# A change to a kernel

A Trainium2 kernel in Tile for eight cores. Each change is traced through the code before it is run; then its result is given, and at the end why.

## The inputs

From the reference program:

~~~python
D_MODEL = 1024
BATCH = 1
SEQ = 1024
DEPTH = 1
CTX_LEN = 256
GRID_W = 64
EPS = 1e-6
N_MOD = 6
MLA_HEADS = 8
Q_LORA = 256
KV_LORA = 128
QK_NOPE = 128
QK_ROPE = 64
V_DIM = 128
ROPE_THETA = 10000.0
ATTN_SCALE = (QK_NOPE + QK_ROPE) ** -0.5
Q_BLOCK = 128
D_INNER = 2 * D_MODEL
SSD_HEADDIM = 64
SSD_HEADS = D_INNER // SSD_HEADDIM
SSD_GROUPS = 4
HEADS_PER_GROUP = SSD_HEADS // SSD_GROUPS
D_STATE = 128
CONV_W = 5
CONV_DIM = D_INNER + 2 * SSD_GROUPS * D_STATE
CHUNK = 128
D_FF = -(-8 * D_MODEL // (3 * 256)) * 256
IN_SIZES = (Q_LORA, KV_LORA, QK_ROPE, D_INNER, CONV_DIM, 2 * SSD_HEADS, 2 * D_MODEL)
D_IN_PROJ = sum(IN_SIZES)
kernel_name = "hybrid_mla_ssd_dit_layer"
_first_inputs = setup_float32
_narrow_inputs = setup_float32
~~~

The reference program's inputs, by name, type and shape, before any split over the cores:

~~~text
x: bfloat16 [1, 1024, 1024]
c: bfloat16 [1, 1024]
ctx: bfloat16 [1, 256, 1024]
c_ctx: bfloat16 [1024]
w_ada: bfloat16 [1, 1024, 6144]
b_ada: bfloat16 [1, 6144]
w_norm_mix: bfloat16 [1, 1024]
w_in: bfloat16 [1, 1024, 7680]
w_q_norm: bfloat16 [1, 256]
w_uq: bfloat16 [1, 256, 1536]
w_kv_norm: bfloat16 [1, 128]
w_ukv: bfloat16 [1, 128, 2048]
conv_w: bfloat16 [1, 5, 3072]
conv_b: bfloat16 [1, 3072]
dt_bias: bfloat16 [1, 2, 32]
a_log: bfloat16 [1, 2, 32]
d_skip: bfloat16 [1, 32]
w_ssd_norm: bfloat16 [1, 2048]
w_o_mla: bfloat16 [1, 1024, 1024]
w_o_ssd: bfloat16 [1, 2048, 1024]
w_out: bfloat16 [1, 1024, 1024]
w_norm_ffn: bfloat16 [1, 1024]
w_ffn_in: bfloat16 [1, 1024, 5632]
w_ffn_down: bfloat16 [1, 2816, 1024]
w_norm_final: bfloat16 [1024]
~~~

## The kernel

This version passes the check below. Parts that the changes do not touch are left out, as marked.

~~~python
from contextlib import ExitStack
import numpy as np
import concourse.bass as bass
from concourse import mybir
F16 = mybir.dt.float16
BF = mybir.dt.bfloat16
F32 = mybir.dt.float32
AF = mybir.ActivationFunctionType
ALU = mybir.AluOpType
EPS = 1e-6
ASC = float(192 ** -0.5)
P = 128
def input_shard_spec():
    ax = ("core_a", "core_b", "hbm")
    return {
        "x": (None, ax, None),
        "ctx": (None, ax, None),
        "w_uq": (None, None, ax),
        "w_ukv": (None, None, ax),
    }
def _tables():
    t = np.arange(1024)
    freqs = 10000.0 ** (-np.arange(16) / 16.0)
    ang = np.concatenate([(t // 64)[:, None] * freqs, (t % 64)[:, None] * freqs], axis=1)
    cs, sn = np.cos(ang), np.sin(ang)
    rope_tok = np.concatenate([cs, sn], axis=1).astype(np.float32)
# ... lines 27 to 36 left out
    ii = np.arange(128)
    tri = np.zeros((128, 5, 128), np.float32)
    tri[:, 0] = np.eye(128)
    tri[:, 1] = ii[:, None] <= ii[None, :]
    tri[:, 2] = ii[:, None] >= ii[None, :]
    tri[:, 3] = ii[:, None] > ii[None, :]
    tri[:, 4] = ii[:, None] < ii[None, :]
    return rope_tok, rope_t, sel, tri
def kernel(tc, ins, outs):
    nc = tc.nc
# ... lines 47 to 51 left out
    tri_d = nc.inline_tensor(tri_np.astype(np.float16), name="trih")
    tri_f = nc.inline_tensor(tri_np[:, 0:3].copy(), name="trif")
    x, ctx = ins["x"][0], ins["ctx"][0]
    w_in = ins["w_in"][0].rearrange("(k p) c -> p k c", p=P)
    pid = nc.partition_id()
    V, S, G, T = nc.vector, nc.scalar, nc.gpsimd, nc.tensor
    chain = []
    def load(dst, src, depth=3):
        i = nc.sync.dma_start(out=dst, in_=src)
        if len(chain) >= depth:
            tc.add_manual_dep(i.ins, chain[-depth].ins.name,
                              mybir.DependencyInfo(mybir.DependencyClass.Sync, mybir.DependencyReason.DATA),
                              reason="throttle")
        chain.append(i)
        return i
    def after(i, j):
        tc.add_manual_dep(i.ins, j.ins.name,
                          mybir.DependencyInfo(mybir.DependencyClass.NoSync, mybir.DependencyReason.DATA),
                          reason="order")
        return i
    with tc.sbuf_pool(name="sb", bufs=1) as pool, tc.psum_pool(name="ps", bufs=1) as pp, ExitStack() as es:
        D = es.enter_context(tc.sbuf_pool(name="sbD", bufs=1))
        W = es.enter_context(tc.sbuf_pool(name="sbW", bufs=1))
        esM = ExitStack()
        B = esM.enter_context(tc.sbuf_pool(name="sbB", bufs=1))
        esA = ExitStack()
        A = esA.enter_context(tc.sbuf_pool(name="sbA", bufs=1))
        def mm():
            return pp.tile([P, 512], F32, name="mm", bufs=3)
        def tp(dt=F16):
            return pp.tile([P, 512 if dt == F32 else 1024], dt, name="tp", bufs=2)
        prA = A.tile([16, P], BF, name="prA")
        prB = A.tile([10, P], BF, name="prB")
        prD = A.tile([12, P], BF, name="prD")
        prC = A.tile([23, P], BF, name="prC")
        def row(v):
            return v.rearrange("(a p) -> a p", p=P)
        wa_d = ins["w_ada"][0].rearrange("(k p) c -> p k c", p=P)
        wada1 = A.tile([P, 8, 256], BF, name="wada1")
        wxb = A.tile([P, 8, 384], BF, name="wxb")
        xbc = A.tile([P, 1280], F16, name="xbc")
        hTc = A.tile([P, 8, 8, 32], F16, name="hTc")
        cdiag = A.tile([P, 15, P], F16, name="cdiag")
        uT = A.tile([P, 3, 1288], F16, name="uT", tag="wu")
        xo = pool.tile([P, 1024], BF, name="xo")
        xco = pool.tile([32, 1024], BF, name="xco")
        tri = pool.tile([P, 5, P], F16, name="tri")
# ... lines 99 to 102 left out
        nc.sync.dma_start(out=xo[:], in_=x)
        nc.sync.dma_start(out=tri[:], in_=tri_d[:])
        S.dma_start(out=prA[0:8], in_=row(ins["c"][0]))
        S.dma_start(out=prA[8:16], in_=row(ins["c_ctx"]))
# ... lines 107 to 110 left out
        nc.sync.dma_start(out=xco[:], in_=ctx)
        ident = tri[:, 0]
        identb = pool.tile([P, P], BF, name="identb")
        V.tensor_copy(identb[:], ident)
        hTg = [A.tile([P, 8, 4, 128], F16, name="hTg%d" % i) for i in range(2)]
        wm = A.tile([P, 8, 512], BF, name="wm", tag="wm", bufs=1)
        load(wm[:, 0:4, 0:448], w_in[:, 0:4, 0:448])
        load(wm[:, 4:8, 0:448], w_in[:, 4:8, 0:448])
        load(wm[:, :, 448:512], w_in[:, :, 5568:5632])
        load(wxb[:, :, 256:384], w_in[:, :, bass.ds(bc * 128 + 4544, 128)])
        ropo = A.tile([P, 64], F32, name="ropo")
        load(ropo[:], rope_tok_d[bass.ds(pid * 128, 128), :])
# ... lines 123 to 125 left out
        wfi = ins["w_ffn_in"][0].rearrange("(k p) c -> p k c", p=P)
        wfd = ins["w_ffn_down"][0].rearrange("(k p) c -> p k c", p=P)
        def ring(pl, n, a, b):
            t = pl.tile([P, 4096], BF, name="ring" + str(n), bufs=n)
            return t[:, 0:a * b].rearrange("p (a b) -> p a b", a=a)
        def ring_load(pl, n, src, a, b):
            t = ring(pl, n, a, b)
            load(t, src, depth=2)
            return t
        def rows4(w, j, pl, n):
            m = min(4, w.shape[1] - 4 * j)
            return ring_load(pl, n, w[:, 4 * j:4 * j + m], m, 1024)
        mod1s = pool.tile([P, 4], F32, name="mod1s")
        mod1a = pool.tile([P, 8, 4], F32, name="mod1a")
        mod2s = pool.tile([P, 8], F32, name="mod2s")
        mod2a = pool.tile([P, 8, 8], F32, name="mod2a")
        agb = []
        for n in (512, 512, 256):
            t = W.tile([P, 4096], F16, name="ring4", bufs=4)
            agb.append(t[:, 0:8 * n].rearrange("p (r f) -> p r f", r=8))
        ag_s = pool.tile([P, 576], F16, name="ag_s")
        ag = pool.tile([P, 8, 576], F16, name="ag", tag="ag", bufs=1)
        pa_s = pool.tile([P, 8, 128], F16, name="pa_s", tag="pas", bufs=1)
        pa = pool.tile([P, 8, 128], F16, name="pa")
        pb_s = pool.tile([P, 8, 258], BF, name="pb_s", tag="pbs", bufs=1)
        pb = pool.tile([P, 8, 258], BF, name="pb")
        with tc.collective(replica_groups=[list(range(8))],
                           shared_outs=[mod1a[:], mod2a[:], hTg[0][:], hTg[1][:], hTc[:], ag[:], pa[:], pb[:]] + agb, sems=11) as cc:
            def bcast(i, dst, src, **kw):
                inc = cc.remote_dma_broadcast_einops(dst, src, remote_sem=cc.sems[i], **kw)
                cc.wait_inc(cc.sems[i], inc, acquire=[dst])
            warm = A.tile([P, 2], F32, name="warm")
            V.memset(warm[:], 0.0)
            S.activation(warm[:, 0:1], warm[:, 1:2], AF.Silu)
            def columns(src, n, name):
                pt = tp(BF)
                T.transpose(pt[:, 0:n], src[:], identb[0:n, 0:n])
                t = pool.tile([P, n], F32, name=name)
                V.tensor_copy(t[:], pt[:, 0:n])
                return t
            pra = columns(prA, 16, "pra")
            csil = A.tile([P, 8, 2], F16, name="csil")
            S.activation(csil[:].rearrange("p k i -> p i k"), pra[:].rearrange("p (i k) -> p i k", i=2), AF.Silu)
            prb = columns(prB, 10, "prb")
            nhalf = pool.tile([P, 16], F32, name="nhalf")
            V.memset(nhalf[:], -0.5)
            def rstd_of(ss, n, dim, np_=P):
                r = pool.tile([P, 16], F32, name="rstd", bufs=4)
                V.tensor_scalar(r[:np_, 0:n], ss, 1.0 / dim, EPS, ALU.mult, ALU.add)
                G.tensor_tensor(out=r[:np_, 0:n], in0=r[:np_, 0:n], in1=nhalf[:np_, 0:n], op=ALU.pow)
                return r
            def sumsq(src, acc, eng, np_=P, w=1024):
                j = pool.tile([P, 1024], BF, name="junk_" + eng, bufs=1)
                if eng == "S":
                    return S.activation(j[:np_, 0:w], src, AF.Square, accum_out=acc)
                else:
                    return V.scalar_tensor_tensor(out=j[:np_, 0:w], in0=src, scalar=1.0, in1=src, op0=ALU.mult,
                                           op1=ALU.mult, accum_out=acc)
            ET = mybir.EngineType
            with tc.manual_schedule(engines={ET.Pool}):
                ss = pool.tile([P, 16], F32, name="ss")
                sumsq(xo[:, 0:512], ss[:, 0:1], "S", w=512)
                sumsq(xo[:, 512:1024], ss[:, 1:2], "V", w=512)
                V.tensor_tensor(out=ss[:, 2:3], in0=ss[:, 0:1], in1=ss[:, 1:2], op=ALU.add)
                ro = rstd_of(ss[:, 2:3], 1, 1024)
                def ada(w, bias, dst):
                    n = w.shape[2] // 128
                    mp = mm()
                    for j in range(n):
                        for k in range(8):
                            T.matmul(mp[:, 2 * j:2 * j + 2], lhsT=w[:, k, j * 128:(j + 1) * 128], rhs=csil[:, k],
                                     start=(k == 0), stop=(k == 7))
                    V.tensor_tensor(out=dst[:].rearrange("p (j i) -> p j i", i=2),
                                    in0=mp[:, 0:2 * n].rearrange("p (j i) -> p j i", i=2),
                                    in1=bias.unsqueeze(2).to_broadcast([P, n, 2]), op=ALU.add)
                ada(wada1, prb[:, 8:10], mod1s)
                xno = A.tile([P, 1024], F16, name="xno", tag="xa", bufs=1)
                V.tensor_scalar(xno[:], xo[:], ro[:, 0:1], None, ALU.mult)
                sumsq(xco[:], ss[0:32, 3:4], "S", 32)
                roc = rstd_of(ss[0:32, 3:4], 1, 1024, 32)
                xnc = A.tile([32, 1024], F16, name="xnc", tag="xb", bufs=1)
                V.tensor_scalar(xnc[:], xco[:], roc[0:32, 0:1], None, ALU.mult)
                bcast(0, mod1a[:], mod1s[:], repeat="R p f -> S p R f")
                pt = tp()
                for k in range(8):
                    T.transpose(pt[:, k * 128:(k + 1) * 128], xno[:, k * 128:(k + 1) * 128], ident)
                ptc = tp()
                for k in range(8):
                    T.transpose(ptc[:, k * 32:(k + 1) * 32], xnc[:, k * 128:(k + 1) * 128], tri[0:32, 0, 0:32])
                mod = mod1a[:].rearrange("p r (j i) -> p (r j) i", i=2)
                s1 = pool.tile([P, 2, 8], F32, name="s1")
                for i in range(2):
                    V.scalar_tensor_tensor(out=s1[:, i], in0=mod[:, 8:16, i], scalar=1.0, in1=prb[:, 0:8],
                                           op0=ALU.add, op1=ALU.mult)
                hTo = pool.tile([P, 8, 128], F16, name="hTo")
                hTco = A.tile([P, 8, 32], F16, name="hTco")
                for q in range(2):
                    for k in range(4 * q, 4 * q + 4):
                        if k % 2:
                            S.activation(hTo[:, k], pt[:, k * 128:(k + 1) * 128], AF.Identity, bias=mod[:, k, 0:1],
                                         scale=s1[:, 0, k:k + 1])
                        else:
                            h_last = V.tensor_scalar(hTo[:, k], pt[:, k * 128:(k + 1) * 128], s1[:, 0, k:k + 1],
                                                     mod[:, k, 0:1], ALU.mult, ALU.add)
                    bcast(1 + q, hTg[q][:], hTo[:, 4 * q:4 * q + 4], repeat="R p k f -> S p R k f")
                for k in range(8):
                    S.activation(hTco[:, k], ptc[:, k * 32:(k + 1) * 32], AF.Identity,
                                 bias=mod[:, k, 1:2], scale=s1[:, 1, k:k + 1])
                bcast(7, hTc[:], hTco[:], repeat="R p k f -> S p R k f")
                G.dma_start(out=prC[20:22], in_=row(ins["w_q_norm"][0]))
                G.dma_start(out=prC[22:23], in_=row(ins["w_kv_norm"][0]))
                G.dma_start(out=prC[0:2], in_=cb[bass.ds(pid * 2, 2)])
                G.dma_start(out=prC[2:3], in_=cb[bass.ds(bc + 16, 1)])
                G.dma_start(out=prC[3:13], in_=cw[:, bass.ds(pid * 2, 2)])
                G.dma_start(out=prC[13:18], in_=cw[:, bass.ds(bc + 16, 1)])
                G.dma_start(out=prC[18:20], in_=row(ins["w_ssd_norm"][0])[bass.ds(pid * 2, 2)])
                load(wxb[:, :, 0:256], w_in[:, :, bass.ds(pid * 256 + 2496, 256)])
                tc.add_manual_dep(chain[-1].ins, h_last.ins.name,
                                  mybir.DependencyInfo(mybir.DependencyClass.Sync, mybir.DependencyReason.DATA),
                                  reason="after the exchange")
                wz = A.tile([P, 8, 256], BF, name="wz")
                load(wz[:], w_in[:, :, bass.ds(pid * 256 + 448, 256)])
                ropt = B.tile([64, 2, 1024], F16, name="ropt")
                load(ropt[:], rope_t_d[:])
                trif = pool.tile([P, 3, P], F32, name="trif")
                load(trif[:], tri_f[:])
                sel = pool.tile([P, 8], F16, name="sel")
                nc.sync.dma_start(out=sel[64:128, :], in_=sel_d[:, bass.ds(pid, 1), :])
                dtb = pool.tile([P, 8], BF, name="dtb")
                nc.sync.dma_start(out=dtb[:].rearrange("p (d h) -> p d h", d=2),
                                  in_=ins["dt_bias"][0][:, bass.ds(pid * 4, 4)].partition_broadcast(P))
                alog = pool.tile([P, 8], BF, name="alog")
                nc.sync.dma_start(out=alog[:].rearrange("p (d h) -> p d h", d=2),
                                  in_=ins["a_log"][0][:, bass.ds(pid * 4, 4)].partition_broadcast(P))
                dsk = pool.tile([P, 4], BF, name="dsk")
                nc.sync.dma_start(out=dsk[:], in_=ins["d_skip"][0][bass.ds(pid * 4, 4)].partition_broadcast(P))
                wuq = pool.tile([P, 2, 192], BF, name="wuq")
                nc.sync.dma_start(out=wuq[:], in_=ins["w_uq"][0].rearrange("(k p) c -> p k c", p=P))
                wukv = pool.tile([P, 256], BF, name="wukv")
                nc.sync.dma_start(out=wukv[:], in_=ins["w_ukv"][0])
                po = mm()
                for k in range(8):
                    T.matmul(po[:], lhsT=hTo[:, k], rhs=wm[:, k], start=(k == 0), stop=(k == 7))
                pc = mm()
                for k in range(8):
                    T.matmul(pc[0:32, 256:512], lhsT=hTco[:, k], rhs=wm[:, k, 256:512], start=(k == 0), stop=(k == 7))
                lo = A.tile([P, 512], F32, name="lo", tag="xa", bufs=1)
                V.tensor_copy(lo[:], po[:])
                lc = A.tile([32, 512], F32, name="lc", tag="xb", bufs=1)
                S.copy(lc[:, 256:512], pc[0:32, 256:512])
                ss2 = pool.tile([P, 4], F32, name="ss2")
                V.memset(ss2[:], 1.0)
                sumsq(lo[:, 0:256], ss2[:, 0:1], "S", w=256)
                sumsq(lo[:, 256:384], ss2[:, 1:2], "V", w=128)
                sumsq(lc[:, 256:384], ss2[0:32, 2:3], "V", 32, w=128)
                V.tensor_scalar(ss2[:, 0:1], ss2[:, 0:1], 0.5, None, ALU.mult)
                r2 = rstd_of(ss2[:, 0:3], 3, 128)
                ln = A.tile([P, 512], F16, name="ln")
                lnc = A.tile([32, 512], F16, name="lnc")
                V.tensor_scalar(ln[:, 0:256], lo[:, 0:256], r2[:, 0:1], None, ALU.mult)
                V.tensor_scalar(ln[:, 256:384], lo[:, 256:384], r2[:, 1:2], None, ALU.mult)
                V.tensor_scalar(lnc[:, 256:384], lc[:, 256:384], r2[0:32, 2:3], None, ALU.mult)
                V.tensor_copy(lnc[:, 384:512], lc[:, 384:512])
                V.tensor_copy(ln[:, 448:512], lo[:, 448:512])
                rt = A.tile([P, 4, 32], F32, name="rt")
                cosb = ropo[:, 0:32].unsqueeze(1).to_broadcast([P, 2, 32])
                sinb = ropo[:, 32:64].unsqueeze(1).to_broadcast([P, 2, 32])
                kr2 = lo[:, 384:448].rearrange("p (a b) -> p a b", a=2)
                V.tensor_tensor(out=rt[:, 0:2], in0=kr2, in1=cosb, op=ALU.mult)
                V.tensor_tensor(out=rt[:, 2:4], in0=kr2, in1=sinb, op=ALU.mult)
                V.tensor_tensor(out=ln[:, 384:416], in0=rt[:, 0], in1=rt[:, 3], op=ALU.subtract)
                V.tensor_tensor(out=ln[:, 416:448], in0=rt[:, 1], in1=rt[:, 2], op=ALU.add)
                pt = tp()
                for j in range(4):
                    T.transpose(pt[:, j * 128:(j + 1) * 128], ln[:, j * 128:(j + 1) * 128], ident)
                for j in range(2):
                    T.transpose(pt[:, 512 + j * 32:544 + j * 32], lnc[:, 256 + j * 128:384 + j * 128], tri[0:32, 0, 0:32])
                prc = columns(prC, 23, "prc")
                V.tensor_scalar(ag_s[:, 0:128], pt[:, 0:128], prc[:, 20:21], None, ALU.mult)
                V.tensor_scalar(ag_s[:, 128:256], pt[:, 128:256], prc[:, 21:22], None, ALU.mult)
                S.activation(ag_s[:, 256:384], pt[:, 256:384], AF.Copy, scale=prc[:, 22:23])
                V.tensor_scalar(ag_s[:, 384:416], pt[:, 512:544], prc[:, 22:23], None, ALU.mult)
                S.copy(ag_s[:, 416:544], pt[:, 384:512])
                V.tensor_copy(ag_s[:, 544:576], pt[:, 544:576])
                bcast(3, ag[:], ag_s[:], repeat="R p f -> S p R f")
            for tl in (2, 0, 1):
                for k in range(5):
                    col = 3 + 2 * k + tl if tl < 2 else 13 + k
                    V.tensor_scalar(cdiag[:, tl * 5 + k], ident, prc[:, col:col + 1], None, ALU.mult)
            V.memset(uT[:, :, 0:2], 0.0)
            V.memset(uT[:, :, 1026:1030], 0.0)
            V.memset(uT[:, :, 1286:1288], 0.0)
            zs = B.tile([P, 8, 256], F16, name="zs")
            xc = B.tile([P, 4, 1280], F16, name="xc")
            segs = [(0, 512, 2), (512, 512, 2), (1024, 256, 6)]
            def rhs_h(k, si):
                t = hTg[k // 4]
                return t[:, 4 * si:4 * si + 4, k % 4] if si < 2 else hTc[:, :, k]
            def project(si, tls):
                t0, n, off = segs[si]
                for tl in tls:
                    ps = mm()
                    for k in range(8):
                        i = T.matmul(ps[:, 0:n], lhsT=wxb[:, k, tl * 128:(tl + 1) * 128], rhs=rhs_h(k, si),
                                     start=(k == 0), stop=(k == 7))
                    (V.tensor_copy if tl % 2 else S.copy)(uT[:, tl, t0 + off:t0 + off + n], ps[:, 0:n])
                return i
            def conv(si, tls):
                t0, n, off = segs[si]
                for tl in tls:
                    ps = mm()
                    for k in range(5):
                        i = T.matmul(ps[:, 0:n], lhsT=cdiag[:, tl * 5 + k], rhs=uT[:, tl, t0 + off - 2 + k:t0 + off - 2 + k + n],
                                     start=(k == 0), stop=(k == 4))
                    dst = xbc[:, t0:t0 + n] if tl == 2 else xc[:, tl, t0:t0 + n]
                    a = S.activation(dst, ps[:, 0:n], AF.Silu, bias=prc[:, tl:tl + 1])
                    if tl < 2:
                        after(a, dec_last)
                return i
            esP = ExitStack()
            esP.enter_context(tc.manual_schedule(engines={ET.Pool}))
            if True:
                ps2 = [mm(), mm()]
                for q in range(2):
                    for si in range(2):
                        for k in range(4 * q, 4 * q + 4):
                            T.matmul(ps2[si][:], lhsT=wxb[:, k, 256:384], rhs=rhs_h(k, si), start=(k == 0), stop=(k == 7))
                for si in range(2):
                    S.copy(uT[:, 2, 512 * si + 2:512 * si + 514], ps2[si][:])
                project(2, (2,))
                for si, (t0, n, off) in enumerate(segs):
                    bc_last = conv(si, (2,))
                    bcast(8 + si, agb[si], xbc[:, t0:t0 + n], repeat="R p f -> S p R f")
            project(0, (0, 1))
            for si, (t0, n, off) in enumerate(segs):
                load(xc[:, 2:4, t0:t0 + n], agb[si][:, bass.ds(pid // 2 * 2, 2), :])
            wada2 = A.tile([P, 8, 512], BF, name="wada2", tag="wm", bufs=1)
            load(wada2[:], wa_d[:, :, bass.ds(pid * 512 + 2048, 512)], depth=1)
            nc.sync.dma_start(out=prD[0:8], in_=row(ins["w_norm_ffn"][0]))
            nc.sync.dma_start(out=prD[8:12], in_=ba[bass.ds(pid * 4 + 16, 4)])
            wg_c = [ring_load(W, 4, w_in[:, :, 5632 + j * 512:5632 + (j + 1) * 512], 8, 512) for j in range(4)]
            agc = pool.tile([P, 2, 256], F16, name="agc")
            V.tensor_copy(agc[:, 0].rearrange("p (r t) -> p r t", r=8), ag[:, :, 384:416])
            V.tensor_copy(agc[:, 1].rearrange("p (r t) -> p r t", r=8), ag[:, :, 544:576])
            dps = mm()
            for j in range(10):
                lhs = ag[64:128, j, 416:544] if j < 8 else agc[64:128, 1, (j - 8) * 128:(j - 7) * 128]
                T.matmul(dps[:, j * 8:(j + 1) * 8], lhsT=lhs, rhs=sel[64:128, :], start=True, stop=True)
            dt = pool.tile([P, 10, 8], F32, name="dt")
            V.tensor_tensor(out=dt[:], in0=dps[:, 0:80].rearrange("p (a b) -> p a b", b=8),
                            in1=dtb[:].unsqueeze(1).to_broadcast([P, 10, 8]), op=ALU.add)
            sp = S.activation(dt[:], dt[:], AF.Softplus)
            an = pool.tile([P, 8], F32, name="an")
            after(S.activation(an[:], alog[:], AF.Exp), sp)
            ad = pool.tile([P, 2, 10, 4], F32, name="ad")
            for d in range(2):
                V.tensor_tensor(out=ad[:, d], in0=dt[:, :, 4 * d:4 * d + 4],
                                in1=an[:, 4 * d:4 * d + 4].unsqueeze(1).to_broadcast([P, 10, 4]), op=ALU.mult)
            V.tensor_scalar(ad[:], ad[:], -1.0, None, ALU.mult)
            project(1, (0, 1))
            cps = mm()
            adf = ad[:].rearrange("p d c h -> p d (c h)")
            T.matmul(cps[:, 0:40], lhsT=trif[:, 1], rhs=adf[:, 0], start=True, stop=True)
            T.matmul(cps[:, 40:80], lhsT=trif[:, 2], rhs=adf[:, 1], start=True, stop=True)
            ones_f = pool.tile([P, P], F32, name="ones_f")
# ... lines 391 to 393 left out
            tot = pool.tile([P, 80], F32, name="tot")
            V.tensor_copy(tot[:], tps[:, 0:80])
            dec = pool.tile([P, 2, 10, 4], F32, name="dec")
            dof = pool.tile([P, 2, 10, 4], F32, name="dof")
            dst_ = pool.tile([P, 2, 10, 4], F32, name="dstt")
            S.activation(dec[:].rearrange("p d c h -> p (d c h)"), tot[:], AF.Exp)
            S.activation(dof[:].rearrange("p d c h -> p (d c h)"), cps[:, 0:80], AF.Exp)
            dech = A.tile([P, 10, 2, 4], F32, name="dech")
# ... lines 402 to 409 left out
            adh = pool.tile([P, 2, 10, 4], F16, name="adh")
            V.tensor_copy(adh[:], ad[:])
            project(2, (0, 1))
            xtk = B.tile([P, 10, 384], F16, name="xtk")
            def tokens(si, js=None):
                t0, n, off = segs[si]
                for j in js or range(t0 // 128, (t0 + n) // 128):
                    pt = tp()
                    for tl in range(3):
                        T.transpose(pt[:, tl * 128:(tl + 1) * 128], xc[:, tl, j * 128:(j + 1) * 128], ident)
                    V.tensor_copy(xtk[:, j], pt[:, 0:384])
            conv(0, (0, 1))
            tokens(0)
            kT = B.tile([P, 1280], F16, name="kT")
            krT = B.tile([P, 1280], F16, name="krT")
            vv = B.tile([P, 10, P], F16, name="vv")
            qT = B.tile([P, 1024], F16, name="qT")
            qrT = B.tile([P, 1024], F16, name="qrT")
# ... lines 428 to 431 left out
            for i in range(3):
                ps = mm()
                rhs = ag[:, 4 * i:4 * i + 4, 256:384] if i < 2 else agc[:, 0]
                n = 512 if i < 2 else 256
                T.matmul(ps[:, 0:n], lhsT=wukv[:, 0:128], rhs=rhs, start=True, stop=True)
                V.tensor_copy(kT[:, i * 512:i * 512 + n], ps[:, 0:n])
            for i in range(3):
                ps = mm()
                js = range(4 * i, min(4 * i + 4, 10))
                for a, j in enumerate(js):
                    lhs = ag[:, j, 256:384] if j < 8 else agc[:, 0, (j - 8) * 128:(j - 7) * 128]
                    T.matmul(ps[:, a * 128:(a + 1) * 128], lhsT=lhs, rhs=wukv[:, 128:256], start=True, stop=True)
                S.copy(vv[:, 4 * i:4 * i + len(js)].rearrange("p a b -> p (a b)"), ps[:, 0:128 * len(js)])
            wsw = B.tile([P, 2, 64], BF, name="wsw")
            after(V.tensor_copy(wsw[:, :, 0:32], wuq[:, :, 160:192]), dec_last)
            after(V.tensor_copy(wsw[:, :, 32:64], wuq[:, :, 128:160]), dec_last)
            for i in range(2):
                rq = [ag[:, 4 * i:4 * i + 4, 0:128], ag[:, 4 * i:4 * i + 4, 128:256]]
                ps = mm()
                for k in range(2):
                    T.matmul(ps[:], lhsT=wuq[:, k, 0:128], rhs=rq[k], start=(k == 0), stop=(k == 1))
                S.copy(qT[:, i * 512:(i + 1) * 512], ps[:])
                pa1 = mm()
                for k in range(2):
# ... lines 456 to 460 left out
                t1 = A.tile([64, 512], F32, name="rq1", tag="xa", bufs=1)
                t2 = A.tile([64, 512], F32, name="rq2", tag="xb", bufs=1)
# ... lines 463 to 471 left out
            s2 = pool.tile([P, 8], F32, name="s2")
# ... lines 473 to 475 left out
            dece_a = A.tile([P, 5, 2, 4, 64], F16, name="dece", tag="wm", bufs=1)
            dece_b = B.tile([P, 3, 2, 4, 64], F16, name="dece_b")
            dece = [dece_a[:, i] for i in range(5)] + [dece_b[:, i] for i in range(3)]
            st = B.tile([P, 10, 2, 256], BF, name="st")
            H = B.tile([P, 9, 2, 256], BF, name="H")
            def xs_b(j):
                return xtk[:, j, 0:256].rearrange("p (h q) -> p h q", h=4)
            def expand(*js):
                for i in js:
                    G.tensor_copy(dece[i], dech[:, i + 1].unsqueeze(3).to_broadcast([P, 2, 4, 64]))
            xdds = {}
            def sx(j, E_):
                xdds[j] = A.tile([P, 2, 4, 64], BF, name="xdd", bufs=4)
                E_.tensor_tensor(out=xdds[j][:], in0=xs_b(j).unsqueeze(1).to_broadcast([P, 2, 4, 64]),
                                 in1=dst_[:, :, j].unsqueeze(3).to_broadcast([P, 2, 4, 64]), op=ALU.mult)
            def sm(j):
                ps = mm()
                T.matmul(ps[:], lhsT=xtk[:, j, 256:384], rhs=xdds[j][:].rearrange("p d h q -> p (d h q)"),
                         start=True, stop=True)
                S.copy(st[:, (j + 2) % 10, 0], ps[:, 0:256])
                S.copy(st[:, 9 - j, 1], ps[:, 256:512])
            def h_step(i, E_):
                E_.tensor_tensor(out=H[:, i].rearrange("p d f -> p (d f)"), in0=H[:, i - 1].rearrange("p d f -> p (d f)"),
                                 in1=dece[i - 1].rearrange("p d h q -> p (d h q)"), op=ALU.mult)
                E_.tensor_tensor(out=H[:, i], in0=H[:, i], in1=st[:, i], op=ALU.add)
            def z(j):
                ps = pp.tile([P, 512], F32, name="s", bufs=3)
                for k in range(8):
                    T.matmul(ps[:, 0:256], lhsT=hTg[k // 4][:, j, k % 4], rhs=wz[:, k], start=(k == 0), stop=(k == 7))
                S.activation(zs[:, j], ps[:, 0:256], AF.Silu)
# ... lines 506 to 547 left out
            rows = pool.tile([P, 8, 576], F16, name="rows", tag="ag", bufs=1)[:].rearrange("p a b -> p (a b)")
            gt, grow = rows[:, 0:2048], [rows[:, 2048:3072], rows[:, 3072:4096]]
            onesh = pool.tile([P, P], F16, name="onesh")
# ... lines 551 to 557 left out
            sq = pool.tile([P, 8], F32, name="sq")
            order = (3, 4, 2, 5, 1, 6, 0, 7)
            st_a, st_s = {}, {}
            def ssd_pool(i):
                j = order[i]
                xd = B2.tile([P, 2, 4, 64], BF, name="xd", bufs=3)
                xD = B2.tile([P, 4, 64], BF, name="xD", bufs=3)
                lw = [B2.tile([P, 4, P], F16, name="lw", bufs=4) for d in range(2)]
                for d in range(2):
                    G.tensor_tensor(out=lw[d][:], in0=tri[:, 3 + d].unsqueeze(1).to_broadcast([P, 4, P]),
                                    in1=adh[:, d, j].unsqueeze(2).to_broadcast([P, 4, P]), op=ALU.mult)
                G.tensor_tensor(out=xd[:], in0=xs_b(j).unsqueeze(1).to_broadcast([P, 2, 4, 64]),
# ... lines 570 to 573 left out
            def ssd_seg(i):
# ... lines 575 to 577 left out
                for d in range(2):
                    dp = mm()
                    for h in range(4):
                        T.matmul(dp[:, h * 128:(h + 1) * 128], lhsT=s["lw"][d][:, h], rhs=tri[:, 1 + d],
                                 start=True, stop=True)
                    dps_.append(dp)
                gp = tp(F32)
                T.matmul(gp[:, 0:128], lhsT=xc[:, 2, j * 128:(j + 1) * 128], rhs=cT, start=True, stop=True)
                yo = mm()
# ... lines 587 to 589 left out
                for d in range(2):
                    e = B2.tile([P, 4, P], BF, name="e", bufs=2)
                    S.activation(e[:].rearrange("p a b -> p (a b)"), dps_[d][:], AF.Exp)
                    es_.append(e)
                gm = B2.tile([P, 2, P], BF, name="gm", bufs=2)
                V.tensor_tensor(out=gm[:], in0=gp[:, 0:128].unsqueeze(1).to_broadcast([P, 2, P]), in1=tri[:, 1:3],
                                op=ALU.mult)
                t1 = B2.tile([P, 2, 4, 64], BF, name="t1", bufs=2)
# ... lines 598 to 600 left out
            def ssd_m(i):
                s = st_s[i]
                s["m"] = []
                for d in range(2):
                    m = B2.tile([P, 4, P], BF, name="m", bufs=4)
                    V.tensor_tensor(out=m[:], in0=s["e"][d][:], in1=s["gm"][:, d].unsqueeze(1).to_broadcast([P, 4, P]),
                                    op=ALU.mult)
                    s["m"].append(m)
            def ssd_y(i):
# ... lines 610 to 619 left out
                yb = B2.tile([P, 256], BF, name="yb", bufs=2)
                V.tensor_tensor(out=yb[:], in0=yd[:, 0:256], in1=zs[:, j], op=ALU.mult)
                jk = B2.tile([P, 256], BF, name="jk", bufs=1)
                S.activation(jk[:], yb[:], AF.Square, accum_out=sq[:, j:j + 1])
                s["yb"] = yb
            def ssd_t(i):
                j, s = order[i], st_s[i]
                pt = tp(BF)
                for q in range(2):
                    T.transpose(pt[:, q * 128:(q + 1) * 128], s["yb"][:, q * 128:(q + 1) * 128], identb[:])
                for q in range(2):
                    V.tensor_scalar(pb_s[:, j, q * 128:(q + 1) * 128], pt[:, q * 128:(q + 1) * 128],
                                    prc[:, 18 + q:19 + q], None, ALU.mult)
                V.tensor_copy(pb_s[:, j, 256:257], sq[:, j:j + 1])
                V.tensor_tensor(out=pb_s[:, j, 257:258], in0=sq[:, j:j + 1], in1=pb_s[:, j, 256:257], op=ALU.subtract)
            def at_score(i):
                mx = B2.tile([P, 10], F32, name="mx", bufs=2)
                sps = []
                for c in range(3):
                    n = 512 if c < 2 else 256
                    sp = pp.tile([P, 512], F32, name="s", bufs=3)
                    T.matmul(sp[:, 0:n], lhsT=qT[:, i * 128:(i + 1) * 128],
# ... lines 642 to 646 left out
                V.reduce_max(out=mx[:, 3:4], in_=mx[:, 0:3], axis=mybir.AxisListType.X)
                V.tensor_scalar(mx[:, 4:5], mx[:, 3:4], -ASC, None, ALU.mult)
                st_a[i] = dict(sp=sps, mx=mx)
            def at_exp(i):
                s = st_a[i]
                pe = B2.tile([P, 1280], F16, name="pe", bufs=2)
                for c, (sp, n) in enumerate(s["sp"]):
                    S.activation(pe[:, c * 512:c * 512 + n], sp[:, 0:n], AF.Exp, bias=s["mx"][:, 4:5], scale=ASC,
                                 accum_out=s["mx"][:, 5 + c:6 + c])
                s["pe"] = pe
            def at_pt(i):
                s = st_a[i]
                peT = B2.tile([P, 10, P], F16, name="peT", bufs=2)
                for a, b in ((0, 8), (8, 10)):
                    pt = tp()
                    for j in range(a, b):
                        T.transpose(pt[:, (j - a) * 128:(j - a + 1) * 128], s["pe"][:, j * 128:(j + 1) * 128], ident)
                    (V.tensor_copy if a else S.copy)(peT[:, a:b].rearrange("p a b -> p (a b)"), pt[:, 0:128 * (b - a)])
                s["peT"] = peT
            def at_pv(i):
                s = st_a[i]
                ps = mm()
                for j in range(10):
                    T.matmul(ps[:, 0:128], lhsT=s["peT"][:, j], rhs=vv[:, j], start=(j == 0), stop=(j == 9))
                s["ps"] = ps
            def at_y(i):
                s = st_a[i]
                V.reduce_sum(out=s["mx"][:, 8:9], in_=s["mx"][:, 5:8], axis=mybir.AxisListType.X)
                V.reciprocal(s["mx"][:, 9:10], s["mx"][:, 8:9])
                yq = B2.tile([P, P], F16, name="yq", bufs=2)
                V.tensor_scalar(yq[:], s["ps"][:, 0:128], s["mx"][:, 9:10], None, ALU.mult)
                s["yq"] = yq
            def at_t(i):
                pt = tp()
                T.transpose(pt[:, 0:128], st_a[i]["yq"][:], ident)
                V.tensor_copy(pa_s[:, i], pt[:, 0:128])
            def gate(i):
                ps = mm()
                for k in range(8):
                    T.matmul(ps[:, 0:256], lhsT=hTo[:, k], rhs=wg_c[i // 2][:, k, (i % 2) * 256:(i % 2 + 1) * 256],
                             start=(k == 0), stop=(k == 7))
                sl = gt[:, i * 256:(i + 1) * 256]
                S.activation(sl, ps[:, 0:256], AF.Tanh, scale=0.5)
                G.tensor_scalar(sl, sl, 0.5, 0.5, ALU.mult, ALU.add)
            with tc.manual_schedule(engines={ET.PE, ET.Activation, ET.DVE, ET.Pool}):
# ... lines 692 to 716 left out
            for s, gr in ((0, grow[0]), (3, grow[1])):
                for hh in range(2):
                    dg = B2.tile([P, 4, P], F16, name="dg", bufs=2)
                    G.tensor_tensor(out=dg[:], in0=ident.unsqueeze(1).to_broadcast([P, 4, P]),
                                    in1=mod2[:, 8 * s + 4 * hh:8 * s + 4 * hh + 4, 0].unsqueeze(2).to_broadcast([P, 4, P]),
                                    op=ALU.mult)
                    ps = mm()
                    T.matmul(ps[:], lhsT=onesh[:], rhs=dg[:].rearrange("p a b -> p (a b)"), start=True, stop=True)
                    S.copy(gr[:, hh * 512:(hh + 1) * 512], ps[:])
            wos_c.append(rows4(wos, 3, W, 4))
            wo_c = [rows4(wo, j, W, 4) for j in range(2)]
            def fi_load(pl, n, c):
                j, h = c // 2, c % 2
                if j < 5:
                    return ring_load(pl, n, wfi[:, :, 2816 * h + j * 512:2816 * h + (j + 1) * 512], 8, 512)
                t = ring(pl, n, 8, 512)
                load(t[:, :, 0:256], wfi[:, :, 2560:2816], depth=2)
                load(t[:, :, 256:512], wfi[:, :, 5376:5632], depth=2)
                return t
# ... lines 736 to 738 left out
        sst = D.tile([P, 1], F32, name="sst")
        V.reduce_sum(out=sst[:], in_=pb[:, :, 256:258], axis=mybir.AxisListType.XY)
        rs = rstd_of(sst[:], 1, 2048)
        mix = []
        tm2 = pool.tile([P, 2, 516], F32, name="tm2", tag="pbs", bufs=1)
        tm = [tm2[:, i, 0:512] for i in range(2)]
        for hf in range(2):
            c0 = hf * 512
            ps = mm()
            for k in range(8):
                i = T.matmul(ps[:], lhsT=pa[:, k], rhs=wom_c[k // 4][:, k % 4, c0:c0 + 512], start=(k == 0), stop=(k == 7))
                i_mix = i if hf + k == 0 else i_mix
            V.tensor_tensor(out=tm[hf], in0=ps[:], in1=gt[:, c0:c0 + 512], op=ALU.mult)
        for hf in range(2):
# ... lines 753 to 757 left out
            ts_ = pool.tile([P, 512], F32, name="ts_", tag="pas", bufs=1)
            V.scalar_tensor_tensor(out=ts_[:], in0=ps[:], scalar=rs[:, 0:1], in1=gt[:, 1024 + c0:1024 + c0 + 512],
                                   op0=ALU.mult, op1=ALU.mult)
            t = D.tile([P, 512], F16, name="mix%d" % hf)
# ... lines 762 to 765 left out
        CR = es.enter_context(tc.sbuf_pool(name="sbCR", bufs=1, reuse_waits="tile"))
        C = es.enter_context(tc.sbuf_pool(name="sbC", bufs=1, reuse_waits="tile"))
        def fd_load(pl, n, hf, j):
            m = (8, 8, 6)[j]
            return ring_load(pl, n, wfd[:, 8 * j:8 * j + m, hf * 512:(hf + 1) * 512], m, 512)
        wfd_c = [[], []]
        for c in range(1, 11):
            fi_c.append(fi_load(CR, 10, c))
            if c == 1:
                tc.add_manual_dep(chain[-1].ins, i_mix.ins.name,
                                  mybir.DependencyInfo(mybir.DependencyClass.Sync, mybir.DependencyReason.DATA),
                                  reason="after the exchange")
            if c in (4, 8, 10):
                wfd_c[0].append(fd_load(W, 4, 0, len(wfd_c[0])))
        for j in range(3):
            wfd_c[1].append(fd_load(*((W, 4) if j == 0 else (CR, 10)), 1, j))
        wfi_c = [(fi_c[2 * j], fi_c[2 * j + 1]) for j in range(5)]
        wfi_c.append((fi_c[10][:, :, 0:256], fi_c[10][:, :, 256:512]))
        wnf = C.tile([P, 1024], BF, name="wnf")
        G.dma_start(out=wnf[:], in_=ins["w_norm_final"][:].partition_broadcast(P))
        def transposed(src, evac):
            res = []
            for hf in range(2):
                pt = tp()
                t = C.tile([P, 4, P], F16, name="trT", bufs=4)
                for k in range(4):
                    T.transpose(pt[:, k * 128:(k + 1) * 128], src[hf][:, k * 128:(k + 1) * 128], ident)
                evac(hf, t, pt)
                res.append(t)
            return lambda k: res[k // 4][:, k % 4]
        mixT = transposed(mix, lambda hf, t, pt: V.tensor_copy(t[:].rearrange("p a b -> p (a b)"), pt[:, 0:512]))
        x1 = [C.tile([P, 512], F32, name="x1%d" % i) for i in range(2)]
        ss3 = C.tile([P, 4], F32, name="ss3")
# ... lines 799 to 806 left out
        V.tensor_tensor(out=ss3[:, 2:3], in0=ss3[:, 0:1], in1=ss3[:, 1:2], op=ALU.add)
        r3 = rstd_of(ss3[:, 2:3], 1, 1024)
        xn2 = [C.tile([P, 512], F16, name="xn2%d" % i) for i in range(2)]
        V.tensor_scalar(xn2[0][:], x1[0][:], r3[:, 0:1], None, ALU.mult)
        S.activation(xn2[1][:], x1[1][:], AF.Copy, scale=r3[:, 0:1])
        def h2_evac(hf, t, pt):
            for k in range(4):
                kk = 4 * hf + k
                if hf:
                    S.activation(t[:, k], pt[:, k * 128:(k + 1) * 128], AF.Identity, bias=mod2[:, 8 + kk, 0:1],
                                 scale=s2[:, kk:kk + 1])
                else:
                    V.tensor_scalar(t[:, k], pt[:, k * 128:(k + 1) * 128], s2[:, kk:kk + 1], mod2[:, 8 + kk, 0:1],
                                    ALU.mult, ALU.add)
        h2T = transposed(xn2, h2_evac)
        cols = ((0, 512), (512, 256), (768, 256))
        yp = [pp.tile([P, 512], F32, name="s", bufs=3) for _ in range(3)]
        pend = []
        aTs = []
        def down(g, aT, k0, n):
            c0, w = cols[g]
            for i in range(n):
                k = k0 + i
                T.matmul(yp[g][:, 0:w], lhsT=aT[:, i], rhs=wfd_c[c0 // 512][k // 8][:, k % 8, c0 % 512:c0 % 512 + w],
                         start=(k == 0), stop=(k == 21))
        for j in range(6):
            n = 512 if j < 5 else 256
            gp, up = mm(), mm()
            for k in range(8):
# ... lines 836 to 838 left out
            sg = C.tile([P, 512], F32, name="sg", tag="tm", bufs=2)
            S.activation(sg[:, 0:n], gp[:, 0:n], AF.Silu)
            ac = C.tile([P, 512], BF, name="ac", bufs=2)
            V.tensor_tensor(out=ac[:, 0:n], in0=sg[:, 0:n], in1=up[:, 0:n], op=ALU.mult)
            pt = tp(BF)
            m = n // 128
            for i in range(m):
                T.transpose(pt[:, i * 128:(i + 1) * 128], ac[:, i * 128:(i + 1) * 128], identb[:])
            aT = C.tile([P, 4, P], BF, name="aT", bufs=6)
# ... lines 848 to 855 left out
        fo_s = C.tile([P, 1024], BF, name="fo_s")
        fo = [CR.tile([P, 4096], BF, name="ring10", bufs=10)[:, 0:8 * w].rearrange("p (r f) -> p r f", r=8) for _, w in cols]
        ra = C.tile([P, 8, 1], F32, name="ra")
        x2 = C.tile([P, 1024], F32, name="x2")
        ss4 = C.tile([P, 4], F32, name="ss4")
        orow = out[0].rearrange("(r p) d -> p r d", p=P)
        with tc.collective(replica_groups=[list(range(8))], shared_outs=fo + [ra[:]], sems=4) as cc2:
            def gather(i, dst, src):
                inc = cc2.remote_dma_broadcast_einops(dst, src, remote_sem=cc2.sems[i], repeat="R p f -> S p R f")
                cc2.wait_inc(cc2.sems[i], inc, acquire=[dst])
# ... lines 866 to 877 left out
        for g, (c0, w) in enumerate(cols):
            for r in range(8):
                if r in (3, 7):
                    S.activation(fo[g][:, r], fo[g][:, r], AF.Copy, scale=ra[:, r])
                elif r == 6:
                    G.tensor_scalar(fo[g][:, r], fo[g][:, r], ra[:, r], 1.0, ALU.mult, ALU.mult)
                else:
                    V.tensor_scalar(fo[g][:, r], fo[g][:, r], ra[:, r], None, ALU.mult)
                if r == 7 or (r == 3 and g == 0):
                    r0 = 4 if r == 7 and g == 0 else 0
                    nc.sync.dma_start(out=orow[:, r0:r + 1, c0:c0 + w], in_=fo[g][:, r0:r + 1])
~~~

## The check

Each version is built for the chip and then run in the instruction-level simulator with its race detector on. The run must end, and the outputs must be finite and agree with the reference within bounds. A version can fail by a data race, a semaphore race, a deadlock, NaN or inf, wrong values, a read of memory that it has not written, or a refusal by the build. The simulator fills memory that was never written with NaN and refuses most reads of bytes that still belong to an earlier tile. Tile gives a tile its slot at its first write; tiles of one tag take their slots in the order in which the code first writes them, while other ready work may be reordered; a deadlock over slots is found when the kernel is built.

## Change 1, to the kernel above

~~~diff
--- before.py
+++ after.py
@@ -206,10 +206,10 @@
                 xnc = A.tile([32, 1024], F16, name="xnc", tag="xb", bufs=1)
                 V.tensor_scalar(xnc[:], xco[:], roc[0:32, 0:1], None, ALU.mult)
                 bcast(0, mod1a[:], mod1s[:], repeat="R p f -> S p R f")
-                pt = tp()
+                pts = [tp(), tp()]
                 for k in range(8):
-                    T.transpose(pt[:, k * 128:(k + 1) * 128], xno[:, k * 128:(k + 1) * 128], ident)
-                ptc = tp()
+                    T.transpose(pts[k % 2][:, k * 64 - k % 2 * 64:k * 64 - k % 2 * 64 + 128], xno[:, k * 128:(k + 1) * 128], ident)
+                ptc = pp.tile([P, 1024], F16, name="s", bufs=3)
                 for k in range(8):
                     T.transpose(ptc[:, k * 32:(k + 1) * 32], xnc[:, k * 128:(k + 1) * 128], tri[0:32, 0, 0:32])
                 mod = mod1a[:].rearrange("p r (j i) -> p (r j) i", i=2)
@@ -221,11 +221,12 @@
                 hTco = A.tile([P, 8, 32], F16, name="hTco")
                 for q in range(2):
                     for k in range(4 * q, 4 * q + 4):
+                        pk = pts[k % 2][:, k // 2 * 128:k // 2 * 128 + 128]
                         if k % 2:
-                            S.activation(hTo[:, k], pt[:, k * 128:(k + 1) * 128], AF.Identity, bias=mod[:, k, 0:1],
+                            S.activation(hTo[:, k], pk, AF.Identity, bias=mod[:, k, 0:1],
                                          scale=s1[:, 0, k:k + 1])
                         else:
-                            h_last = V.tensor_scalar(hTo[:, k], pt[:, k * 128:(k + 1) * 128], s1[:, 0, k:k + 1],
+                            h_last = V.tensor_scalar(hTo[:, k], pk, s1[:, 0, k:k + 1],
                                                      mod[:, k, 0:1], ALU.mult, ALU.add)
                     bcast(1 + q, hTg[q][:], hTo[:, 4 * q:4 * q + 4], repeat="R p k f -> S p R k f")
                 for k in range(8):
@@ -295,18 +296,18 @@
                 V.tensor_tensor(out=rt[:, 2:4], in0=kr2, in1=sinb, op=ALU.mult)
                 V.tensor_tensor(out=ln[:, 384:416], in0=rt[:, 0], in1=rt[:, 3], op=ALU.subtract)
                 V.tensor_tensor(out=ln[:, 416:448], in0=rt[:, 1], in1=rt[:, 2], op=ALU.add)
-                pt = tp()
+                pt, pt2 = tp(), tp()
                 for j in range(4):
-                    T.transpose(pt[:, j * 128:(j + 1) * 128], ln[:, j * 128:(j + 1) * 128], ident)
+                    T.transpose((pt if j < 2 else pt2)[:, j * 128:(j + 1) * 128], ln[:, j * 128:(j + 1) * 128], ident)
                 for j in range(2):
-                    T.transpose(pt[:, 512 + j * 32:544 + j * 32], lnc[:, 256 + j * 128:384 + j * 128], tri[0:32, 0, 0:32])
+                    l_last = T.transpose(pt2[:, 512 + j * 32:544 + j * 32], lnc[:, 256 + j * 128:384 + j * 128], tri[0:32, 0, 0:32])
                 prc = columns(prC, 23, "prc")
                 V.tensor_scalar(ag_s[:, 0:128], pt[:, 0:128], prc[:, 20:21], None, ALU.mult)
                 V.tensor_scalar(ag_s[:, 128:256], pt[:, 128:256], prc[:, 21:22], None, ALU.mult)
-                S.activation(ag_s[:, 256:384], pt[:, 256:384], AF.Copy, scale=prc[:, 22:23])
-                V.tensor_scalar(ag_s[:, 384:416], pt[:, 512:544], prc[:, 22:23], None, ALU.mult)
-                S.copy(ag_s[:, 416:544], pt[:, 384:512])
-                V.tensor_copy(ag_s[:, 544:576], pt[:, 544:576])
+                S.activation(ag_s[:, 256:384], pt2[:, 256:384], AF.Copy, scale=prc[:, 22:23])
+                S.activation(ag_s[:, 384:416], pt2[:, 512:544], AF.Copy, scale=prc[:, 22:23])
+                S.copy(ag_s[:, 416:544], pt2[:, 384:512])
+                S.copy(ag_s[:, 544:576], pt2[:, 544:576])
                 bcast(3, ag[:], ag_s[:], repeat="R p f -> S p R f")
             for tl in (2, 0, 1):
                 for k in range(5):
@@ -349,7 +350,9 @@
                 for q in range(2):
                     for si in range(2):
                         for k in range(4 * q, 4 * q + 4):
-                            T.matmul(ps2[si][:], lhsT=wxb[:, k, 256:384], rhs=rhs_h(k, si), start=(k == 0), stop=(k == 7))
+                            i = T.matmul(ps2[si][:], lhsT=wxb[:, k, 256:384], rhs=rhs_h(k, si), start=(k == 0), stop=(k == 7))
+                            if k == 4:
+                                after(i, l_last)
                 for si in range(2):
                     S.copy(uT[:, 2, 512 * si + 2:512 * si + 514], ps2[si][:])
                 project(2, (2,))
~~~

### Trace

1. The diff, hunk by hunk.
 - Hunk 1: `pt = tp()` becomes `pts = [tp(), tp()]`. The eight `xno` transposes alternate between the two tiles at a new column offset. `ptc` moves from tag "tp" (2 banks) to tag "s" (3 banks) as F16 `[P, 1024]`.
 - Hunk 2: the `hTo` evacuations read `pk = pts[k % 2][:, k // 2 * 128:k // 2 * 128 + 128]`. Odd k runs on ScalarE, even k on VectorE.
 - Hunk 3: `pt = tp()` becomes `pt, pt2 = tp(), tp()`. The `ln` transposes j = 0, 1 go to `pt`; j = 2, 3 and both `lnc` transposes go to `pt2`; the last is kept as `l_last`. Four evacuations read `pt2`, and two of them move from VectorE to ScalarE.
 - Hunk 4: the `ps2` matmul is named `i`, and where k == 4 it gets `after(i, l_last)`.

2. Hunk 1, offsets. Written start is `k * 64 - k % 2 * 64`. k=0: 0. k=1: 64-64 = 0. k=4: 256. k=5: 320-64 = 256. k=7: 448-64 = 384, ending at 512. Read start is `k // 2 * 128`: k=0 and 1 give 0, k=4 and 5 give 256, k=7 gives 384. Writer and reader agree in tile and column, so every column that hunk 2 reads was written by the transpose of the same k.

3. Hunk 1, space. `pp` holds "mm" x3, "tp" x2 and "s" x3, which is 8 banks. F16 `[P, 1024]` is 2048 bytes, as is F32 `[P, 512]`, so tag "s" does not grow. That the name serves as the tag is shown by `ring`, which names "ring4" tiles in one pool that `agb` also takes by the same name with bufs=4. `ptc` is F16 and `xnc` is F16, so the transpose output dtype still matches its input.

4. Hunk 1, slots of "tp" up to here. First writes in code order: `columns(prA)`, `columns(prB)`, `pts[0]` (k=0), `pts[1]` (k=1). With two slots, `pts[0]` and `pts[1]` wait for the `prA` and `prB` tiles, each of which has as its one reader the `V.tensor_copy(t[:], pt[:, 0:n])` of its call. Neither reader depends on `pts`. Does the third old tile, `ptc`, queue behind these? No: it now takes a bank of "s", which has no earlier printed user. Lines 99 to 102 and 107 to 110 are left out and nothing is assumed of them.

5. Hunk 2, bank sharing. `pts[0]` is read only by VectorE and `pts[1]` only by ScalarE, and these are separate banks. Both readers need `mod` and `s1`, which come from `mod1a` and `prb`; neither needs a further "tp" tile. So both `pts` tiles can be released once all of `hTo` is evacuated.

6. Hunk 3, what is written and read. `pt` gets columns 0:256. `pt2` gets 256:512 from j = 2, 3, then 512:544 and 544:576 on all 128 partitions from the two `lnc` blocks. Reads: `pt[:, 0:128]`, `pt[:, 128:256]`, `pt2[:, 256:384]`, `pt2[:, 512:544]`, `pt2[:, 384:512]`, `pt2[:, 544:576]`. No read falls on columns left unwritten in its tile. ScalarE with a `[P, 1]` scale and a PSUM input is a legal form, and it writes SBUF.

7. Hunk 3, slots. How many "tp" tiles are needed at once here? The code order is:
 - `pt, pt2 = tp(), tp()`;
 - transposes j=0, 1, the first write of `pt`;
 - transposes j=2, 3, the first write of `pt2`;
 - `prc = columns(prC, 23, "prc")`, whose body does `pt = tp(BF)` and `T.transpose(pt[:, 0:n], src[:], identb[0:n, 0:n])`, the first write of a third tile, here called X. `tp` gives every dtype the same name "tp" and bufs=2, so X draws on the same two slots.
 
 In slots: after `prA`, `prB`, `pts[0]`, `pts[1]`, `pt` and `pt2` take the two slots once `pts[0]` and `pts[1]` are read out. X then needs slot 0 or slot 1, so it needs the release of `pt` or `pt2`.

8. What releases `pt`? A release depends on all accessors. Its readers are `V.tensor_scalar(ag_s[:, 0:128], pt[:, 0:128], prc[:, 20:21], ...)` and the same with `prc[:, 21:22]`. Both read `prc`. What releases `pt2`? Its readers include `S.activation(ag_s[:, 256:384], pt2[:, 256:384], AF.Copy, scale=prc[:, 22:23])` and the 512:544 one with the same scale. Both read `prc`. And `prc` is written by `V.tensor_copy(t[:], pt[:, 0:n])` from X. The chain is: X waits for a release of `pt` or `pt2`; each release waits for a reader of `prc`; `prc` waits for X. Both alternatives close the loop.

9. Can the order be turned so that X comes first? The `prC` DMAs are issued earlier and `prC` does not depend on `ln`, so X's transpose might be ready long before `pt2`'s. But tiles of one tag are first written in the order in which the code writes them, and the code writes `pt` and `pt2` before X. `columns` is not touched by the diff, and only Pool is under the manual schedule there. Does the Python name `pt` inside `columns` shadow and free the outer one? No, it is a local name, and the outer `pt` is still read afterwards. In the earlier version one tile `pt` held one slot and X held the other, which is why that order had an end; now two tiles stand in front of X.

10. Could a partial release help, since `S.copy(ag_s[:, 416:544], pt2[:, 384:512])` and `S.copy(ag_s[:, 544:576], ...)` do not need `prc`? No. A slot goes back for the whole tile, after its last accessor, and two other accessors of `pt2` need `prc`.

11. Hunk 4. `after` adds a NoSync edge between two TensorE instructions. At q=1, k=4 for si=0 and si=1 it puts those matmuls behind `l_last`. `l_last` is bound in the j loop. It needs `lnc`, from `hTco` and `wm`, and nothing from `ps2`. So the edge adds no cycle of its own. The name `i` is not read later from this loop.

12. Weighing. Offsets, shapes, banks and evacuation engines hold. The one fault is the third "tp" tile in the low-rank block: `pt`, `pt2` and the tile of `columns(prC)` need three slots of two, with both holders waiting for the third. It does not depend on timing, since the first-write order is fixed and both releases lead back to `prc`. It is met while slots are given out, before any simulated instruction. The forecast is a deadlock over "tp" slots, found when the kernel is built.

Verdict before the run: it deadlocks (chance of passing: 4 in 100).

### Result

The version deadlocked.

~~~text
concourse.bass_interp.DeadlockException: Deadlock detected!
Tile tp_349 (needed by I-350, InstMatmult from kernel.py::162) is waiting for a slot of tag 'tp' (without tag= or offset=, a tile's tag is its name) of pool 'ps' (bufs=2); all of that tag's slots are held by tp_341, tp_342.
If the tiles on a line above must be live at the same time, raise bufs= for their tag or give some of them another tag.
Core 0, ins I-352, InstTensorCopy from kernel.py::164 deadlocked waiting for instruction I-350, InstMatmult from kernel.py::162 to complete in instruction I-352
Core 0, ins I-353, InstTensorScalarPtr from kernel.py::305 deadlocked waiting for instruction I-352, InstTensorCopy from kernel.py::164 to complete in instruction I-353
Core 0, ins I-354, InstTensorScalarPtr from kernel.py::306 deadlocked waiting for instruction I-352, InstTensorCopy from kernel.py::164 to complete in instruction I-354
Core 0, ins I-354, InstTensorScalarPtr from kernel.py::306 deadlocked waiting for instruction I-353, InstTensorScalarPtr from kernel.py::305 to start in instruction I-354
Core 0, ins I-355, InstActivation from kernel.py::307 deadlocked waiting for instruction I-352, InstTensorCopy from kernel.py::164 to complete in instruction I-355
Core 0, ins I-356, InstActivation from kernel.py::308 deadlocked waiting for instruction I-352, InstTensorCopy from kernel.py::164 to complete in instruction I-356
Core 0, ins I-356, InstActivation from kernel.py::308 deadlocked waiting for instruction I-355, InstActivation from kernel.py::307 to start in instruction I-356
Core 0, ins I-357, InstTensorCopy from kernel.py::309 deadlocked waiting for instruction I-355, InstActivation from kernel.py::307 to start in instruction I-357
Core 0, ins I-357, InstTensorCopy from kernel.py::309 deadlocked waiting for instruction I-356, InstActivation from kernel.py::308 to start in instruction I-357
Core 0, ins I-358, InstTensorCopy from kernel.py::310 deadlocked wait
~~~

## Trying a fix

Steps 7 to 9 found it: `tp_349` is the tile of `columns(prC, 23, "prc")`, while `tp_341` and `tp_342` are `pt` and `pt2`. A repair must let `prc` be made before both slots are held; moving that call ahead keeps the two-bank split.

~~~diff
--- before.py
+++ after.py
@@ -297,4 +297,5 @@
                 V.tensor_tensor(out=ln[:, 384:416], in0=rt[:, 0], in1=rt[:, 3], op=ALU.subtract)
                 V.tensor_tensor(out=ln[:, 416:448], in0=rt[:, 1], in1=rt[:, 2], op=ALU.add)
+                prc = columns(prC, 23, "prc")
                 pt, pt2 = tp(), tp()
                 for j in range(4):
@@ -302,5 +303,4 @@
                 for j in range(2):
                     l_last = T.transpose(pt2[:, 512 + j * 32:544 + j * 32], lnc[:, 256 + j * 128:384 + j * 128], tri[0:32, 0, 0:32])
-                prc = columns(prC, 23, "prc")
                 V.tensor_scalar(ag_s[:, 0:128], pt[:, 0:128], prc[:, 20:21], None, ALU.mult)
                 V.tensor_scalar(ag_s[:, 128:256], pt[:, 128:256], prc[:, 21:22], None, ALU.mult)
~~~

The `prC` transpose now precedes `pt` and `pt2`, and its copy needs neither, so its slot returns and `prc` is ready for their readers. The peak stays at two "tp" slots and no tile is added. The `prC` loads stand earlier and need nothing from `ln`. The remaining risk is a second fault around `ptc` in tag "s" or the edge to `l_last`, but neither shows a cycle in the printed code. Chance of passing: 91 in 100.

The patched version passed the check.

The run confirms that the first-write order prC tile, `pt`, `pt2` ends; the patched version was not run on a chip. The patch cures the fault and keeps the split. It gives up an overlap: `pt` now queues behind the `prC` transpose and its loads. "A repair must let `prc` be made before both slots are held" is too strong: another tag for the tile in `columns` would also break the loop. No run tested hunk 4 alone.

## Why change 1 failed

The deciding rule is the stated one that tiles of one tag are first written in code order, joined to the one that a slot is held until its tile's last accessor. Before the change one `pt` stood there, so the tile that `columns(prC, 23, "prc")` takes through `pt = tp(BF)` had the other slot, and `prc` could be made while `pt` waited for its readers.

On a chip. The build stops while the instructions are being ordered, so no program exists and nothing reaches a chip.

The trace in hindsight. Steps 7 and 8 decided it, and step 9 closed the escape by first-write order; the message bears all three out.

Step 4 left lines 99 to 102 and 107 to 110 open, and the verdict did not rest on them.

To carry over. When one tile of a tag is split into two, count the tiles of that tag first written before the earlier ones' last reads, including those taken inside helpers such as `columns`. Where the count exceeds `bufs`, check whether the last accesses that would free any of the held slots all depend on a tile that still waits for a slot.
